# A change to a kernel

A Trainium2 kernel in Tile. Each change is traced through the code before it is run; then its result is given, and at the end why.

## The inputs

From the reference program:

~~~python
D_MODEL = 1024
BATCH = 1
SEQ = 2048
DEPTH = 1
DEC_BATCH = 8
DEC_SEQ = 4
PAST_LEN = 2048
PAGE_SIZE = 128
ATT_HEAD_DIM = 64
ATT_HEADS = (D_MODEL // 2) // ATT_HEAD_DIM
ATT_KV_HEADS = ATT_HEADS // 4
ATT_GROUP = ATT_HEADS // ATT_KV_HEADS
ATT_WIDTH = ATT_HEADS * ATT_HEAD_DIM
WINDOW = 128
NUM_BUCKETS = 32
MAX_DISTANCE = 128
HG_KEY = 128
HG_VAL = 128
HG_HEADS = (D_MODEL // 2) // HG_VAL
HG_WIDTH = HG_HEADS * HG_VAL
HG_FDIM = HG_HEADS * HG_KEY
HG_CHUNK = 64
MIX_WIDTH = ATT_WIDTH + HG_WIDTH
D_FF = ((8 * D_MODEL // 3 + 127) // 128) * 128
CONV_W = 3
RMS_EPS = 1e-6
SPLITS = (ATT_WIDTH, ATT_KV_HEADS * ATT_HEAD_DIM, ATT_KV_HEADS * ATT_HEAD_DIM,
          HG_FDIM, HG_FDIM, HG_WIDTH, HG_WIDTH)
PROJ_WIDTH = sum(SPLITS)
SPLIT_IDX = [sum(SPLITS[:i + 1]) for i in range(len(SPLITS) - 1)]
kernel_name = 'hymba_swa_sink_hgrn2_convffn_step'
_first_inputs = setup_inputs
_narrow_inputs = setup_inputs
~~~

The reference program's inputs, by name, type and shape:

~~~text
x_prompt: float32 [1, 2048, 1024]
x_sample: float32 [8, 4, 1024]
cache_k_win: float32 [1, 8, 128, 2, 64]
cache_v_win: float32 [1, 8, 128, 2, 64]
state_hgrn: float32 [1, 8, 4, 128, 128]
state_conv: float32 [1, 8, 2, 2816]
norm1_g: float32 [1, 1024]
w_in: float32 [1, 1024, 2816]
attn_sinks: float32 [1, 8]
rel_bias: float32 [32, 8]
lb_gamma: float32 [2, 512]
attn_out_g: float32 [1, 512]
hg_out_g: float32 [1, 512]
w_out: float32 [1, 1024, 1024]
norm2_g: float32 [1, 1024]
w_ffn_in: float32 [1, 1024, 5632]
conv_w: float32 [1, 3, 2816]
conv_b: float32 [1, 2816]
w_ffn_out: float32 [1, 2816, 1024]
final_g: float32 [1024]
~~~

## The kernel

This version passes the check below. Parts that the changes do not touch are left out, as marked.

~~~python
from bisect import insort
from contextlib import ExitStack, contextmanager
import numpy as np
import concourse.bass as bass
import concourse.tile as tile
from concourse import mybir
from concourse._compat import with_exitstack
F32 = mybir.dt.float32
F32R = mybir.dt.float32r
I32 = mybir.dt.int32
U8 = mybir.dt.uint8
BF16 = mybir.dt.bfloat16
AF = mybir.ActivationFunctionType
ALU = mybir.AluOpType
AX = mybir.AxisListType
P = 128
NMASK = 5 * 64 + 128
SEQ = 2048
NS = 32
KT = 8
NH = 4
DFF = 2816
NFF = DFF // P
EPS = 1e-6
NEG = -1.0e30
LEVELS = (64, 32, 16, 8, 4)
STAGES = ('vaq0123gG', 'av0q123gG', 'aqv0123gG', 'avq0123gG')
UNITS = {"v": (6, 7, 8, 9), "a": (0, 1), "q": (2, 3, 4, 5), "0": (10, 11), "1": (12, 13), "2": (14, 15), "3": (16, 17), "g": (18, 19), "G": (20, 21)}
A_ORDER = [[u for c in stages for u in UNITS[c]] for stages in STAGES]
MIX_ORDER = (4, 5, 0, 1, 2, 3, 6, 7)
XTRA = 544
QS = 2
TQ = [512, 512, 544, 512]
BLK = [[(0, 512)], [(0, 512)], [(0, 272), (272, 272)], [(0, 512)]]
TF = [512, 528]
CH = [[(0, 512)], [(0, 264), (264, 264)]]
AHEAD1 = 10
FI_ORDER = [(j, p) for j in range(AHEAD1) for p in (1, 2)]
for _j in range(NFF):
# ... lines 40 to 43 left out
NKP = NFF // 2
FO_ORDER = [(1, 5, 6, 3, 7, 2, 4), (1, 6, 7, 4, 5, 3, 2)]
V_N1, V_N2, V_NF, V_AG, V_HG, V_LB, V_CW, V_CB, V_SK, V_SR = 0, 8, 16, 24, 28, 32, 40, 106, 128, 136
V_N = 137
C_ID, C_M1 = 0, 128
C_N = 144
ENG = {mybir.EngineType.PE, mybir.EngineType.DVE, mybir.EngineType.Activation}
@with_exitstack
def hybrid_step(ctx, tc, ins, outs):
    nc = tc.nc
    LOOK, STEP, WAHEAD, FAHEAD, YAHEAD = 10, 2, 3, 6, 4
    WINDOW, GAP, AHEAD, PEN, SWITCH = 1.0, 0.2, 0.0, 8.0, 1.3
    P_EVAC, P_W, P_SIDE, P_N, P_A, P_H, P_FIN, P_START = 2.0, 1.0, 0.5, 0.8, 0.2, 0.1, 0.0, 1.5
    RESERVE = {"xx": 5}
    U_MIX = 6
    IDLE, OVER = 0.5, 0.1
    P_B = 1.0
    DGAP, SGAP = 0.5, -1.0
    NSUM, NORM, MIX = "23gG", "3gG", "G"
    clk = {"pe": 0.0, "act": 0.0, "dve": 0.0, "pool": 0.0, "sp": 0.0, "link": 0.0}
    wrote, used = {}, {}
    psum = set()
    nc.scalar.preload_act_table_set("natural_log_exp_and_others")
    table = ["e"]
    HOP = {("act", "dve"): 0.14, ("dve", "act"): 0.13, ("pe", "act"): 0.2, ("pe", "dve"): 0.2,
           ("dve", "pe"): 0.26, ("act", "pe"): 0.28}
    tiles, tracked, live, room, left = {}, {}, {}, {}, {}
    class Tile:
        def __init__(self, tag):
            self.tag, self.started, self.freed, self.closed = tag, False, False, False
            self.pend, self.writers = [], 0
    class Lane:
        def __init__(self, prio, background=False, lasting=False):
            self.q, self.tiles, self.kept = [], [], set()
            self.prio, self.background, self.lasting = prio, background, lasting
    class Op:
        def __init__(self, eng, cost, outs, srcs, fn, kind):
            self.eng, self.cost, self.outs, self.srcs, self.fn, self.kind = eng, cost, outs, srcs, fn, kind
            self.lane, self.done, self.stores = None, False, eng == "dma" and any(tiles[n].tag is not None and n not in holds for n in srcs)
    lanes = []
    ctx_lane = [None]
    class Part:
        def __init__(self, ap, part):
            self.ap, self.shape, self.dtype, self.name = ap, ap.shape, ap.dtype, f"{ap.tensor.name}#{part}"
        def bitcast(self, dt):
            p = Part(self.ap.bitcast(dt), 0)
            p.name = self.name
            return p
        def rearrange(self, *args, **kw):
            p = Part(self.ap.rearrange(*args, **kw), 0)
            p.name = self.name
            return p
    class Sub(Part):
        def __init__(self, base, ap, part):
            Part.__init__(self, ap, part)
            inside[self.name] = base.tensor.name
            holds.add(base.tensor.name)
        def __getitem__(self, key):
            s = Part.__new__(Sub)
            s.ap = self.ap[key]
            s.shape, s.dtype, s.name = s.ap.shape, s.ap.dtype, self.name
            return s
    inside, holds = {}, set()
    def plain(a):
        return a.ap if isinstance(a, Part) else a
    def names(*aps):
        return [a.name if isinstance(a, Part) else a.tensor.name for a in aps if isinstance(a, Part) or hasattr(a, "tensor")]
    def tile_of(n):
        if n not in tiles:
            tiles[n] = Tile(None)
        return tiles[n]
    def alloc(pool, shape, dt, tag, name, bufs):
        t = pool.tile(shape, dt, tag=tag, name=name, bufs=bufs)
        n = t.tensor.name
        tiles[n] = Tile(tag)
        tracked.setdefault(tag, {})[n] = tiles[n]
        live.setdefault(tag, 0)
        left.setdefault(tag, [(0.0, "pe")] * bufs)
        room[tag] = bufs
        if ctx_lane[0] is not None:
            ctx_lane[0].tiles.append(n)
        return t
    def free(n, t):
        t.freed = True
        if t.started:
            live[t.tag] -= 1
            insort(left[t.tag], max(wrote.get(n, (0.0, "pe")), used.get(n, (0.0, "pe"))))
        tracked[t.tag].pop(n, None)
    def close(*ts):
        for a in ts:
            n = a if isinstance(a, str) else a.tensor.name
            t = tiles[n]
            if t.closed:
                continue
            t.closed = True
            if not t.pend and not t.freed and t.tag is not None:
                free(n, t)
    def keep(*ts):
        ctx_lane[0].kept.update(names(*ts))
    def ready_at(op):
# ... lines 144 to 160 left out
        return t
    def note(eng, cost, outs, srcs, t):
        if eng == "dma":
            clk["sp"] += 0.48
# ... lines 165 to 191 left out
        cost = op.cost
# ... lines 193 to 218 left out
    def blocked(op):
        for n in op.srcs:
            for p in tiles[n].pend:
                if p is op or not tiles[n].writers:
                    break
                if n in p.outs:
                    return True
        for n in op.outs:
            q = tiles[n].pend
            if q and q[0] is not op:
                return True
        return False
# ... lines 231 to 274 left out
    seq = [0]
    def submit(eng, cost, outs, srcs, fn, kind=None):
        srcs = srcs + [inside[n] for n in {*outs, *srcs} if n in inside]
        for n in (*outs, *srcs):
            tile_of(n)
        op = Op(eng, cost, outs, srcs, fn, kind)
        if ctx_lane[0] is None:
            b = blockers(op)
            if b:
                work(lambda: all(p.done for p in b), {p.lane for p in b})
            work(lambda: fits(op))
            while eng == "pe" and ready_at(op) > clk["pe"] + IDLE:
                p = choose(clk["pe"], until=ready_at(op))
                if p is None:
                    break
                issue(p)
            issue(op)
            return
        seq[0] += 1
        op.seq = seq[0]
        op.lane = ctx_lane[0]
        op.lane.q.append(op)
        for n in {*outs, *srcs}:
            tiles[n].pend.append(op)
            tiles[n].writers += n in outs
# ... lines 300 to 323 left out
    def poll():
        while True:
            op = choose(clk["pe"])
            if op is None:
                return
            issue(op)
    def work(done, wanted=()):
        while not done():
            op = choose(clk["pe"], wanted)
            if op is None:
                raise RuntimeError("no lane can go on: " + str({t: (live[t], room[t]) for t in live}))
            issue(op)
    @contextmanager
    def on(lane):
        old, ctx_lane[0] = ctx_lane[0], lane
        yield
        ctx_lane[0] = old
    def lay(gen, prio=0.0, background=False):
        lane = Lane(prio, background)
        with on(lane):
            for _ in gen:
                pass
        for n in lane.tiles:
            if n not in lane.kept:
                close(n)
        if lane.q:
            lanes.append(lane)
        return lane
    def drain(*ls):
        work(lambda: not any(x.q for x in ls), ls)
    evac = Lane(P_EVAC, lasting=True)
    wlane = Lane(P_W, True, True)
    side = Lane(P_SIDE, lasting=True)
    lanes += [evac, wlane, side]
    def width_of(a):
        return int(np.prod(a.shape[1:]))
    def act(out, in_, func, claim=None, **kw):
        kind = {AF.Exp: "e", AF.Ln: "e", AF.Sigmoid: "s", AF.Silu: "u"}.get(func)
        ptrs = names(kw.get("bias"), kw.get("scale"))
        submit("act", 0.19 + 0.1 * len(ptrs) + width_of(out) / 1204,
               names(out, kw.get("accum_out"), claim),
               names(in_) + ptrs, lambda: nc.scalar.activation(plain(out), plain(in_), func, **kw), kind)
    class Vector:
        def __getattr__(self, op):
            def make(*args, **kw):
                out = kw.get("out", args[0] if args else None)
                srcs = names(*args[1:], *(v for k, v in kw.items() if k not in ("out", "accum_out")))
                rate = 957
                if op in ("tensor_copy", "tensor_scalar"):
                    src = kw.get("in0", args[1] if len(args) > 1 else None)
                    rate *= 1 if src.tensor.name in psum else 2
                ptrs = len(names(kw.get("scalar"), kw.get("scalar1"), kw.get("scalar2")))
                submit("dve", 0.15 + 0.061 * ptrs + width_of(out) / rate, names(out, kw.get("accum_out")), srcs,
                       lambda: getattr(nc.vector, op)(*map(plain, args), **{k: plain(v) for k, v in kw.items()}))
            return make
    dve = Vector()
    def fill(t, v):
        submit("pool", 0.1 + width_of(t) / 1200, names(t), [], lambda: nc.gpsimd.memset(t, v))
    def mm(out, lhsT, rhs, start, stop, more=False):
        n = width_of(out)
        m = width_of(lhsT)
        submit("pe", 0.008 + n / 2296 if lhsT.dtype == F32R else max(m, n) / 571, names(out), names(lhsT, rhs),
               lambda: nc.tensor.matmul(plain(out), lhsT=plain(lhsT), rhs=plain(rhs), start=start, stop=stop,
                                        skip_group_check=more))
    def mm_rows(outs, lhsTs, rhss, start, stop):
        def both():
            for o, a, b in zip(outs, lhsTs, rhss):
                nc.tensor.matmul(plain(o), lhsT=plain(a), rhs=plain(b), start=start, stop=stop)
        submit("pe", 0.012 + width_of(outs[0]) / 2296, names(*outs), names(*lhsTs, *rhss), both)
    def tr(out, in_, identity):
        submit("pe", 0.107, names(out), names(in_, identity), lambda: nc.tensor.transpose(out, in_, identity))
    def dma(dst, src):
        submit("dma", int(np.prod(dst.shape)) * 4 / 330e3, names(dst), names(src), lambda: nc.sync.dma_start(plain(dst), plain(src)))
    cst = ctx.enter_context(tc.tile_pool(name="cst", bufs=1))
    wp = ctx.enter_context(tc.tile_pool(name="wp", bufs=2))
    xp = ctx.enter_context(tc.tile_pool(name="xp", bufs=1))
    sp = ctx.enter_context(tc.tile_pool(name="sp", bufs=1))
    pg = ctx.enter_context(tc.tile_pool(name="pg", bufs=1, space=bass.MemoryType.PSUM))
    pm = ctx.enter_context(tc.tile_pool(name="pm", bufs=1, space=bass.MemoryType.PSUM))
    dp = ctx.enter_context(tc.tile_pool(name="dp", bufs=1, space=bass.MemoryType.DRAM))
    NX, NA, NB, NL = 53, 8, 7, 5
    NRAW, NHL = 4, 6
    def xx(shape, name, dt=F32):
        return alloc(xp, shape, dt, "xx", name, NX)
    def ta(shape, name, dt=F32):
        return alloc(xp, shape, dt, "ta", name, NA)
    def tb(shape, name, dt=F32):
        return alloc(xp, shape, dt, "tb", name, NB)
    def ld(shape, name, dt=F32):
        return alloc(xp, shape, dt, "ld", name, NL)
    def bank(pool, shape, tag, name, bufs):
        t = alloc(pool, shape, F32, tag, name, bufs)
        psum.update(names(t))
        return t
    def gbank(shape, name):
        return bank(pg, shape, "g", name, 2)
    def obank(shape, name):
        return bank(pm, shape, "o", name, 2)
    def mbank(shape, name):
        return bank(pm, shape, "m", name, 4)
    ctx.enter_context(tc.manual_schedule(engines=ENG))
    def small(shape, name, bufs=4):
        return alloc(sp, shape, F32, "s_" + name, name, bufs)
    def hilo(src, hi, lo):
        act(hi, src, AF.Copy)
        dve.tensor_tensor(out=lo, in0=src, in1=hi.bitcast(F32), op=ALU.subtract)
    order = []
    for half in range(2):
# ... lines 432 to 441 left out
    wlow = {(name, u): dp.tile([P, 1024], F32, tag=f"low_{name}{u}", name=f"low_{name}{u}")
            for name, n in (("w_in", len(A_ORDER[0])), ("w_out", KT)) for u in range(n)}
    def load_unit(i, name, u, q):
# ... lines 445 to 447 left out
        if q == 0:
            act(hi, raw, AF.Copy, claim=lo)
            dve.tensor_tensor(out=lo, in0=raw, in1=hi.bitcast(F32), op=ALU.subtract)
            dma(wlow[name, u], lo.bitcast(F32))
        else:
            dma(lo.bitcast(F32), wlow[name, u])
            act(hi, raw, AF.Copy)
        close(raw)
        return hi, lo
    def split_w(i, src, n=512):
        hl = alloc(wp, [P, 1024], F32R, "hl", f"wp{i}", NHL)
        act(hl[:, 0:n], src, AF.Copy)
        dve.tensor_tensor(out=hl[:, n:2 * n], in0=src, in1=hl[:, 0:n].bitcast(F32), op=ALU.subtract)
        return hl[:, 0:n], hl[:, n:2 * n]
    def sums_of(j):
        (_, a1, b1), _, (s2,) = wraw[j]
        dve.tensor_tensor(out=a1, in0=a1, in1=s2, op=ALU.add)
        dve.tensor_tensor(out=b1, in0=b1, in1=s2, op=ALU.subtract)
        close(s2)
    def load_fi(i, j, p):
        def raw(c):
            t = alloc(wp, [P, 1024], F32, "raw", f"wr{i}{c}", NRAW)
            parts = [Sub(t, t[:, 512 * z:512 * z + 512], z) for z in range(2)]
            for z in range(2):
                dma(parts[z], ins["w_fi"][2 * j + c][:, 512 * z:512 * z + 512])
            return t, *parts
# ... lines 474 to 510 left out
    def load_fo(i, p, k, half):
        o, n = (0, 512) if half is None else (256 * half, 256)
        raw = alloc(wp, [P, n], F32, "raw", f"wr{i}", NRAW)
        if p in (1, 2, 4):
            o += 512 * (p == 4)
            dma(raw, ins["w_fo"][k + NKP * (p != 1)][:, o:o + n])
        else:
            dma(raw, fo_sum[k][:, {5: 0, 7: 1, 3: 2, 6: 3}[p], o:o + n])
        w = split_w(i, raw, n)
        close(raw)
        return w
    fo_sum = [dp.tile([P, 4, 512], F32, tag=f"fos{k}", name=f"fos{k}") for k in range(NKP)]
# ... lines 523 to 535 left out
    def prefetch(upto):
        while wnext["load"] < min(upto, len(order)):
            i = wnext["load"]
            name, u, n = order[i]
            with on(wlane):
                if name == "fi":
                    wtiles[i] = load_fi(i, u, n)
                elif name == "fo":
                    wtiles[i] = load_fo(i, u, *n)
                else:
                    wtiles[i] = load_unit(i, name, u, n)
            wnext["load"] += 1
    def take(name, u, width):
        i = wnext["take"]
        assert order[i][:2] == (name, u), (order[i], name, u)
        ahead = WAHEAD if name[0] == "w" else FAHEAD
        prefetch(i + ahead)
        wnext["take"] += 1
        return tuple(t.rearrange("p (k f) -> p k f", f=width) for t in wtiles[i])
    def done(n=None):
        upto = wnext["take"] if n is None else wnext["done"] + n
        while wnext["done"] < upto:
            close(*names(*wtiles.pop(wnext["done"])))
            wnext["done"] += 1
    def gemm(out, terms, first=True, last=True, more=False):
        n = 3 * len(terms)
        i = 0
        for wh, wl, xh, xl in terms:
            for a, b in ((wh, xh), (wh, xl), (wl, xh)):
                mm(out, lhsT=a, rhs=b, start=(first and i == 0), stop=(last and i == n - 1), more=more)
                i += 1
                if i % STEP == 0:
                    poll()
    def tick():
        i = wnext["take"]
        prefetch(i + (WAHEAD if i < len(order) and order[i][0][0] == "w" else FAHEAD))
        poll()
    PARTS = [(0, 128), (128, 128), (256, 256)]
    xraw = []
    vec = cst.tile([P, V_N], F32, tag="vec", name="vec")
# ... lines 576 to 588 left out
    con = cst.tile([P, C_N], F32, tag="con", name="con")
    dma(con, ins["con"])
    ident = con[:, C_ID:C_ID + P]
    reset = cst.tile([P, XTRA], BF16, tag="reset", name="reset")
# ... lines 593 to 595 left out
    ones = cst.tile([P, P], F32, tag="ones", name="ones")
    fill(ones, 1.0)
    epsc = cst.tile([P, 1], F32, tag="epsc", name="epsc")
    fill(epsc, EPS)
    def rms_rstd(acc, width, dim, name, pieces):
        r = tb([P, width], f"rs_{name}")
        for o, n in pieces:
            ps = mbank([P, n], f"ss_{name}")
            mm(ps, lhsT=ones, rhs=acc[:, o:o + n], start=True, stop=True)
            act(r[:, o:o + n], ps, AF.Ln, scale=1.0 / dim, bias=epsc)
            act(r[:, o:o + n], r[:, o:o + n], AF.Exp, scale=-0.5)
        return r
    def add_square(acc, x, name):
        t = (xx if acc is None and name not in ("an", "n1 ") else tb)([P, x.shape[1]], f"sq_{name.strip()}")
        act(t, x, AF.Square)
        if acc is None:
            return t
        dve.tensor_tensor(out=acc, in0=acc, in1=t, op=ALU.add)
        close(t)
        return acc
    accs = {}
    def squares(q, key, get, n, name=None):
        acc = None
        for k in range(n):
            acc = add_square(acc, get(k), name or key)
        keep(acc)
        accs[key, q] = acc
        yield
# ... lines 624 to 639 left out
    def load_x(q, k, alloc=ld):
        t = alloc([P, TQ[q]], f"xr{q}_{k}_")
        dma(t, ins[f"x{q}"][:, k, :])
        return t
    def norm1_sum(q):
        return squares(q, "n1", lambda k: load_x(q, k), KT, name="n1 " if q == 2 else "n1")
    def norm1(q):
        xn[q] = ([], [])
        return norm_hilo(q, "n1", lambda k: load_x(q, k), KT, V_N1, 1024, xn[q], inplace=True)
# ... lines 649 to 678 left out
    lmask = cst.tile([P, NMASK], U8, tag="lmask", name="lmask")
# ... lines 680 to 690 left out
    scr = dp.tile([8, 384], F32, tag="scr", name="scr")
    bias = []
    def build_bias():
        rps = mbank([8, 384], "rps")
        mm(rps, lhsT=one_b[:, 384:392], rhs=one_b[:, :384], start=True, stop=True)
# ... lines 696 to 706 left out
        for h2 in range(4):
# ... lines 708 to 710 left out
            bt = cst.tile([P, 2, 256], F32, tag=f"bias{h2}", name=f"bias{h2}")
# ... lines 712 to 714 left out
    def bias_sample():
# ... lines 716 to 733 left out
        dve.tensor_tensor(out=bias_s[:, :, P:160].rearrange("p z (b t) -> p z b t", t=4),
                          in0=btmp.rearrange("p (z b) t -> p z b t", z=2),
                          in1=bneg.rearrange("p (z b) -> p z b", z=2).unsqueeze(3).to_broadcast([P, 2, 8, 4]), op=ALU.add)
        return bias_s
    lbt = cst.tile([P, 3, NH], F32, tag="lbt", name="lbt")
# ... lines 739 to 742 left out
    with on(side):
        dve.tensor_tensor(out=lm, in0=g0, in1=g1, op=ALU.max)
        dve.tensor_tensor(out=e0, in0=g0, in1=lm, op=ALU.subtract)
        dve.tensor_tensor(out=e1, in0=g1, in1=lm, op=ALU.subtract)
        act(e0, e0, AF.Exp)
        act(e1, e1, AF.Exp)
        dve.tensor_tensor(out=e1, in0=e0, in1=e1, op=ALU.add)
        dve.reciprocal(e1, e1)
        dve.tensor_tensor(out=lm, in0=e0, in1=e1, op=ALU.mult)
        dve.tensor_scalar(out=lbt[:, 0, :], in0=lm, scalar1=1.0e-18, scalar2=None, op0=ALU.max)
        dve.tensor_scalar(out=lbt[:, 1, :], in0=lm, scalar1=-1.0, scalar2=1.0, op0=ALU.mult, op1=ALU.add)
        dve.tensor_scalar(out=lbt[:, 2, :], in0=lm, scalar1=1.0, scalar2=None, op0=ALU.subtract)
    close(lm, e0, e1)
    ctail = cst.tile([P, NFF, 2], F32, tag="ctail", name="ctail")
    fill(ctail, 0.0)
    kprev = [None]
    vprev = [None]
# ... lines 760 to 763 left out
    def prod(q, name, u, w, src, pname):
        xh, xl = src
        for o, n in BLK[q]:
            ps = gbank([P, n], pname)
            gemm(ps, [(w[0][:, k, :], w[1][:, k, :], xh[k][:, o:o + n], xl[k][:, o:o + n]) for k in range(KT)])
            with on(evac):
                yield o, n, ps
            close(ps)
    def att_proj(q, units, st):
        T = TQ[q]
# ... lines 774 to 779 left out
        for u in units:
# ... lines 781 to 783 left out
            for o, n, ps in prod(q, "w_in", u, w, xn[q], "ga"):
                if u == 0:
                    hi, lo = kh[:, o:o + n], kl[:, o:o + n]
                    act(hi, ps, AF.Copy)
                    dve.tensor_tensor(out=lo, in0=ps, in1=hi.bitcast(F32), op=ALU.subtract)
                    if q in (QS, 3) and o + n == T:
                        dve.tensor_copy(st["kraw"], ps[:, n - st["kraw"].shape[1]:n])
                elif u == 1:
                    act(vt[:, o:o + n], ps, AF.Copy)
                else:
                    act(qo[:, u - 2, o:o + n], ps, AF.Copy, scale=0.125)
            if u == 5:
                lay(attention(q, st), P_A)
                close(kh, kl, vt, qo)
                if st["kraw"] is not None:
                    close(st["kraw"])
            done()
            tick()
    def attention(q, st):
        (kh, kl), vt, qo = st["k"], st["vt"], st["qo"]
        kj = kprev[0]
        vp = []
        def pad_v(src):
            vtp = mbank([P, P], "vtp")
            tr(vtp, src, ident)
            v = xx([P, 8, 64], "vpad", F32R)
            fill(v.bitcast(F32), 0.0)
            src = vtp.rearrange("p (a d) -> p a d", a=2)
            act(v[:, 0:4:3, :], src, AF.Copy)
            dve.tensor_tensor(out=v[:, 4:8:3, :], in0=src, in1=v[:, 0:4:3, :].bitcast(F32), op=ALU.subtract)
            return v
        if kj is not None:
            for t, s in zip(kj, (kh, kl)):
                dve.tensor_copy(t[:, P:256], s[:, 0:P].bitcast(F32))
        vlast = pad_v(vprev[0]) if q else None
        if q:
            close(vprev[0])
        qhl = {}
        def split_q(j):
            qh, ql = tb([P, 4, P], "qh", F32R), tb([P, 4, P], "ql", F32R)
            hilo(qo[:, :, j * P:(j + 1) * P], qh, ql)
            qhl[j] = (qh, ql)
        split_q(0)
        vp.append(pad_v(vt[:, 0:P]))
        yield
        def scores(j, hp):
            has = not (q == 0 and j == 0)
            nk = 256 if has else P
            if j == 0:
                kc = kj if has else (kh[:, 0:P], kl[:, 0:P])
            else:
                kc = (kh[:, (j - 1) * P:(j + 1) * P], kl[:, (j - 1) * P:(j + 1) * P])
            vb = [vlast if j == 0 else vp[j - 1], vp[j]] if has else [vp[j]]
            qh, ql = qhl[j]
            rows = [slice(64 * kv, 64 * kv + 64) for kv in range(2)]
            mx = small([P, 4], "mx", 2)
            ngm = small([P, 4], "ngm", 2)
            den = small([P, 4], "den", 2)
            es = small([P, 4], "es", 2)
            sps_ = [mbank([P, 2, nk], "sps") for _ in range(2)]
            for c2 in range(2):
                c = 2 * hp + c2
                for i, (a, b) in enumerate(((qh, kc[0]), (qh, kc[1]), (ql, kc[0]))):
                    mm_rows([t[:, c2, :] for t in sps_], [a[r, c, :] for r in rows], [b[r, :] for r in rows],
                            start=(i == 0), stop=(i == 2))
            pt = [ta([P, 2, nk], "pp") for _ in range(2)]
            for c2 in range(2):
                for kv in range(2):
                    sink = V_SK + 4 * kv + 2 * hp + c2
                    dve.tensor_tensor_reduce(out=pt[kv][:, c2, :], in0=sps_[kv][:, c2, :],
                                             in1=bias[2 * kv + hp][:, c2, 256 - nk:256], scale=1.0,
                                             scalar=vec[:, sink:sink + 1], op0=ALU.add, op1=ALU.max,
                                             accum_out=mx[:, 2 * kv + c2:2 * kv + c2 + 1])
            dve.tensor_scalar(out=ngm, in0=mx, scalar1=-1.0, scalar2=None, op0=ALU.mult)
            sinks = vec[:, V_SK:V_SK + 8].rearrange("p (v h c) -> p h v c", v=2, h=2)[:, hp]
            dve.tensor_tensor(out=es.rearrange("p (v c) -> p v c", v=2), in0=sinks,
                              in1=mx.rearrange("p (v c) -> p v c", v=2), op=ALU.subtract)
            act(es, es, AF.Exp)
            for c in range(4):
                act(pt[c // 2][:, c % 2, :], pt[c // 2][:, c % 2, :], AF.Exp, bias=ngm[:, c:c + 1],
                    accum_out=den[:, c:c + 1])
            return j, hp, pt, vb, nk, den, es
        def scale(u):
            j, hp, pt, vb, nk, den, es = u
            dve.tensor_tensor(out=den, in0=den, in1=es, op=ALU.add)
            dve.reciprocal(den, den)
            for c in range(4):
                p_ = pt[c // 2][:, c % 2, :]
                dve.tensor_scalar(out=p_, in0=p_, scalar1=den[:, c:c + 1], scalar2=None, op0=ALU.mult)
            return j, hp, pt, vb, nk
        opsd = {}
        def flip(u, kb):
            j, hp, pt, vb, nk = u
            tp = mbank([P, 4, P], "tp")
            for c in range(4):
                tr(tp[:, c, :], pt[c // 2][:, c % 2, kb * P:(kb + 1) * P], ident)
            th = tb([P, 4, P], "th", F32R)
            tl = tb([P, 4, P], "tl", F32R)
            act(th, tp, AF.Copy)
            dve.tensor_tensor(out=tl, in0=tp, in1=th.bitcast(F32), op=ALU.subtract)
            return u, kb, th, tl
        def values(f):
            (j, hp, pt, vb, nk), kb, th, tl = f
            last = nk // P - 1
            if hp == 0 and kb == 0:
                opsd[j] = obank([P, 4, P], "ops")
            ops = opsd[j][:, 2 * hp:2 * hp + 2, :].rearrange("p a d -> p (a d)")
            vf = vb[kb].rearrange("p a d -> p (a d)")
            for kv in range(2):
                vh, vl = vf[:, P * kv:P * kv + P], vf[:, 256 + P * kv:256 + P * kv + P]
                for i, (a, b) in enumerate(((vh, th), (vh, tl), (vl, th))):
                    mm(ops, lhsT=a, rhs=b[:, 2 * kv:2 * kv + 2, :].rearrange("p a d -> p (a d)"),
                       start=(kv == 0 and kb == 0 and i == 0), stop=(kv == 1 and kb == last and i == 2))
            if hp == 1 and kb == last:
                act(qo[:, :, j * P:(j + 1) * P], opsd.pop(j), AF.Copy)
        prev = None
        pend = None
        for j in range(4):
            for hp in range(2):
                if pend is not None:
                    values(pend)
                if prev is not None:
                    pend = flip(prev, 0)
                cur = scores(j, hp)
                yield
                if pend is not None:
                    values(pend)
                    pend = flip(prev, 1) if prev[4] > P else None
                prev = scale(cur)
                if hp == 1 and j < 3:
                    split_q(j + 1)
                    vp.append(pad_v(vt[:, (j + 1) * P:(j + 2) * P]))
# ... lines 916 to 918 left out
        if q < 3:
# ... lines 920 to 922 left out
            keep(*kprev[0])
            for t, s in zip(kprev[0], (kh, kl)):
                dve.tensor_copy(t[:, 0:P], s[:, 384:512].bitcast(F32))
            vprev[0] = alloc(sp, [P, P], F32, "vlast", "vlast", 1)
# ... lines 927 to 954 left out
    def attention_sample(qo, kraw, vt, bias_s):
        dma(outs["nks"], kraw)
        dma(outs["nvs"], vt[:, 512:544])
        qbd = xx([P, 8, 4, 2, 4], "qbd")
        fill(qbd, 0.0)
        for kv in range(2):
            r = slice(64 * kv, 64 * kv + 64)
            dve.tensor_copy(qbd[r, :, :, kv, :], qo[r, :, 512:544].rearrange("p c (b t) -> p b t c", t=4))
        ck, cv = [], []
        for z in range(2):
# ... lines 965 to 1008 left out
        ops = obank([P, 8, 4, 2, 4], "opss")
# ... lines 1010 to 1014 left out
        for kv in range(2):
# ... lines 1016 to 1018 left out
    def val_proj(q):
        xh, xl = xn[q]
        vh = [xx([P, 512], f"vh{q}{j}") for j in range(4)]
# ... lines 1022 to 1024 left out
        for g in range(2):
# ... lines 1026 to 1047 left out
            tick()
        vhs[q] = vh
    def bview(t, b, w=512):
        return t[:, :w].rearrange("p (n two b) -> p n two b", two=2, b=b)
    def head_proj(q, h):
        T = TQ[q]
# ... lines 1054 to 1056 left out
        for o, n, ps in prod(q, "w_in", 0, w, xn[q], "gf"):
            act(sg[:, o:o + n], ps, AF.Copy)
        done()
        tick()
        w = take("w_in", 11 + 2 * h, P)
        for o, n, ps in prod(q, "w_in", 0, w, xn[q], "gq"):
# ... lines 1063 to 1072 left out
    def gate_pair(q, h):
        T = TQ[q]
        raw = xx([P, T], "graw")
        w = take("w_in", 18 + h, P)
        for o, n, ps in prod(q, "w_in", 0, w, xn[q], "gg"):
            act(raw[:, o:o + n], ps, AF.Copy)
        done()
        tick()
        w = take("w_in", 19 + h, P)
        g = xx([P, T], "gate")
        for i, (o, n, ps) in enumerate(prod(q, "w_in", 0, w, xn[q], "gg")):
            act(g[:, o:o + n], ps, AF.Sigmoid)
            if i == 0:
                sg = tb([P, T], "gsg")
                act(sg, raw, AF.Sigmoid)
            dve.scalar_tensor_tensor(out=g[:, o:o + n], in0=ps, scalar=vec[:, V_HG + h + 1:V_HG + h + 2],
                                     in1=g[:, o:o + n], op0=ALU.mult, op1=ALU.mult)
        with on(side):
            dve.scalar_tensor_tensor(out=raw, in0=raw, scalar=vec[:, V_HG + h:V_HG + h + 1], in1=sg,
                                     op0=ALU.mult, op1=ALU.mult)
            for i, t in enumerate((raw, g)):
                m = mixt[q, 4 + h + i]
                dve.tensor_tensor(out=m, in0=m, in1=t, op=ALU.mult)
# ... lines 1096 to 1098 left out
    def hgrn(q, h, sg, qs):
        T = TQ[q]
        vh = vhs[q]
        lbc, oml, nml = lbt[:, 0, h:h + 1], lbt[:, 1, h:h + 1], lbt[:, 2, h:h + 1]
        cb = xx([P, T], "cb")
# ... lines 1104 to 1106 left out
        kk = sg
        act(kk, sg, AF.Identity, scale=nml, bias=oml)
        A = xx([P, 4, P], "amat")
        fill(A, 0.0)
        yield
        ek, eq = ta([P, T], "ek"), ta([P, T], "eq")
        f4 = [t.rearrange("p (n f) -> p n f", f=4) for t in (eq, cb)]
        dve.tensor_tensor(out=f4[0], in0=f4[1], in1=f4[1][:, :, 1:2].to_broadcast([P, T // 4, 4]), op=ALU.subtract)
        act(ek, eq, AF.Exp, scale=-1.0)
        act(eq, eq, AF.Exp)
        dve.tensor_tensor(out=ek, in0=ek, in1=kk, op=ALU.mult)
        dve.tensor_tensor(out=eq, in0=eq, in1=qs, op=ALU.mult)
        ps = mbank([P, 4, P], "lps0")
        for c in range(4):
            mm(ps[:, c, :], lhsT=ek[:, c * P:(c + 1) * P], rhs=eq[:, c * P:(c + 1) * P], start=True, stop=True)
        dve.copy_predicated(out=A, mask=lmask[:, 320:448].unsqueeze(1).to_broadcast([P, 4, P]), data=ps)
        smp = hgrn_sample(h, ek, eq, vh) if q == QS else iter(())
        next(smp, None)
        lev = {}
        def level(b):
            e = ta([P, 512], "lev")
            ev, cv_, qv, kv_ = bview(e, b), bview(cb, b), bview(qs, b), bview(kk, b)
            n = 512 // (2 * b)
            dve.tensor_tensor(out=ev, in0=cv_, in1=cv_[:, :, 0:1, b - 1:b].to_broadcast([P, n, 2, b]), op=ALU.subtract)
            act(ev[:, :, 1, :], ev[:, :, 1, :], AF.Exp)
            act(ev[:, :, 0, :], ev[:, :, 0, :], AF.Exp, scale=-1.0)
            lev[b] = e
        def level2(b):
            ev, qv, kv_ = bview(lev[b], b), bview(qs, b), bview(kk, b)
            dve.tensor_tensor(out=ev[:, :, 1, :], in0=ev[:, :, 1, :], in1=qv[:, :, 1, :], op=ALU.mult)
            dve.tensor_tensor(out=ev[:, :, 0, :], in0=ev[:, :, 0, :], in1=kv_[:, :, 0, :], op=ALU.mult)
        def pairs(b):
            r0 = P - b
            ps = mbank([r0, 4, 64], "lps")
            for c in range(4):
                l = lev[b][:, c * P:(c + 1) * P]
                mm(ps[:, c, :], lhsT=l[:, :r0], rhs=bview(l, b, P)[:, :, 1, :], start=True, stop=True)
            li = LEVELS.index(b)
            m = lmask[:r0, 64 * li:64 * li + 64].rearrange("p (n b) -> p n b", b=b)
            dve.copy_predicated(out=A[:r0].rearrange("p c (n two b) -> p c n two b", two=2, b=b)[:, :, :, 1, :],
                                mask=m.unsqueeze(1).to_broadcast([r0, 4, 64 // b, b]),
                                data=ps.rearrange("p c (n b) -> p c n b", b=b))
        for b in LEVELS:
            level(b)
            level2(b)
            pairs(b)
            yield
        cb4 = cb[:, :512].rearrange("p (c t) -> p c t", t=P)
        ke = ta([P, T], "ke")
        dve.tensor_tensor(out=ke[:, :512].rearrange("p (c t) -> p c t", t=P), in0=cb4[:, :, P - 1:P].to_broadcast([P, 4, P]),
                          in1=cb4, op=ALU.subtract)
        if q == QS:
            cs8 = cb[:, 512:544].rearrange("p (b t) -> p b t", t=4)
            dve.tensor_tensor(out=ke[:, 512:544].rearrange("p (b t) -> p b t", t=4),
                              in0=cs8[:, :, 3:4].to_broadcast([P, 8, 4]), in1=cs8, op=ALU.subtract)
        act(ke, ke, AF.Exp)
        ebl = small([P, 12], "ebl")
# ... lines 1164 to 1170 left out
        dve.tensor_tensor(out=qe, in0=qe, in1=qs, op=ALU.mult)
        ktp = mbank([P, 4, P], "ktp")
        for c in range(4):
            tr(ktp[:, c, :], ke[:, c * P:(c + 1) * P], ident)
        kt = tb([P, 4, P], "kt")
        act(kt, ktp, AF.Copy)
        yield
        ups = mbank([P, 4, P], "ups")
        hv = slice(h * P, (h + 1) * P)
        for c in range(4):
            mm(ups[:, c, :], lhsT=kt[:, c, :], rhs=vh[c][:, hv], start=True, stop=True)
        ss = [state[h]]
        sm = ta([P, 3, P], "smid")
        for c in range(4):
            S = ss[-1]
# ... lines 1186 to 1193 left out
        yield
        ops = obank([P, 4, P], "oph")
        for c in range(4):
            mm(ops[:, c, :], lhsT=vh[c][:, hv], rhs=A[:, c, :], start=True, stop=ss[c] is None)
            if ss[c] is not None:
                mm(ops[:, c, :], lhsT=ss[c], rhs=qe[:, c * P:(c + 1) * P], start=False, stop=True)
        osq = tb([P, T], "osq")
        act(osq[:, :512], ops.rearrange("p c t -> p (c t)"), AF.Square)
        pcs = [(0, 512)]
        if q == 3:
# ... lines 1204 to 1214 left out
        keep(t)
        dve.tensor_tensor(out=t[:, :512], in0=ops.rearrange("p c t -> p (c t)"), in1=r[:, :512], op=ALU.mult)
        if q == QS:
            dve.tensor_tensor(out=t[:, 512:544], in0=ops_s, in1=r[:, 512:544], op=ALU.mult)
        for _ in smp:
            yield
    def hgrn_sample(h, ek, eq, vh):
        w = slice(512, 544)
        hv = slice(h * P, (h + 1) * P)
        vs = vh[4]
        ps = mbank([NS, NS], "lpss")
        mm(ps, lhsT=ek[:, w], rhs=eq[:, w], start=True, stop=True)
        A = small([NS, NS], "amats", 2)
        fill(A, 0.0)
        dve.copy_predicated(out=A, mask=lmask[0:NS, 320:320 + NS], data=ps)
        ke, qe, ebl = yield
        tps = mbank([NS, P], "ktps")
        tr(tps, ke[:, w], ident)
        kt = ta([NS, P], "kts")
        act(kt, tps, AF.Copy)
        s0 = [ld([P, 4, P], "s0") for _ in range(2)]
        for z in range(2):
            dma(s0[z], ins["st"][:, h, 4 * z:4 * z + 4, :])
        ops_s = mbank([P, NS], "ophs")
        mm(ops_s, lhsT=vs[:, hv], rhs=A, start=True, stop=False)
        for z in range(2):
            for b in range(4):
                bb = 4 * z + b
                mm(ops_s[:, 4 * bb:4 * bb + 4], lhsT=s0[z][:, b, :],
                                 rhs=qe[:, 512 + 4 * bb:516 + 4 * bb], start=False, stop=(bb == 7))
        yield ops_s
        for z in range(2):
            vm = ta([NS, 4, P], "vm")
            dve.tensor_tensor(out=vm, in0=vs[:, hv].unsqueeze(1).to_broadcast([NS, 4, P]),
                              in1=bm[:, 4 * z:4 * z + 4].unsqueeze(2).to_broadcast([NS, 4, P]), op=ALU.mult)
            yield
            ups = mbank([P, 4, P], "upss")
            mm(ups.rearrange("p b v -> p (b v)"), lhsT=kt, rhs=vm.rearrange("p b v -> p (b v)"),
                             start=True, stop=True)
            for b in range(4):
                dve.scalar_tensor_tensor(out=s0[z][:, b, :], in0=s0[z][:, b, :], scalar=ebl[:, 4 + 4 * z + b:5 + 4 * z + b],
                                         in1=ups[:, b, :], op0=ALU.mult, op1=ALU.add)
            dma(outs["nss"][:, h, 4 * z:4 * z + 4, :], s0[z])
    bm = cst.tile([NS, 8], F32, tag="bm", name="bm")
# ... lines 1259 to 1285 left out
    def split_mix(q):
        mh, ml = mhl[q] = ([], [])
        for k in MIX_ORDER:
            t = mixt.pop((q, k))
            mh.append(xx([P, TQ[q]], f"mh{q}{k}", F32R))
            act(mh[-1], t, AF.Copy)
            ml.append(xx([P, TQ[q]], f"ml{q}{k}", F32R))
            keep(mh[-1], ml[-1])
            dve.tensor_tensor(out=ml[-1], in0=t, in1=mh[-1].bitcast(F32), op=ALU.subtract)
            close(t)
            yield
    x1d = [[[dp.tile([P, TF[h]], F32, tag=f"x1d{h}{c}{u}", name=f"x1d{h}{c}{u}") for u in range(KT)] for c in range(2)]
           for h in range(2)]
    yd = [[[dp.tile([P, TF[h]], F32, tag=f"yd{h}{c}{j}", name=f"yd{h}{c}{j}") for j in range(NFF)] for c in range(2)]
          for h in range(2)]
    xs1 = cst.tile([P, KT, 16], F32, tag="xs1", name="xs1")
    def mixer_out(q, ahead=None):
# ... lines 1303 to 1305 left out
        T, F = TQ[q], TF[half]
# ... lines 1307 to 1339 left out
    def norm2(q):
        half, c = q // 2, q % 2
        F = TF[half]
# ... lines 1343 to 1347 left out
        ops = xops.setdefault(half, {})
        def normal(k):
            dve.scalar_tensor_tensor(out=h[k], in0=h[k], scalar=vec[:, V_N2 + k:V_N2 + k + 1], in1=r,
                                     op0=ALU.mult, op1=ALU.mult)
        def split(p, k, src):
            hi, lo = ((ta if p == 6 else xx)([P, F], f"{z}_x{half}{p}{k}_", F32R) for z in ("hi", "lo"))
            keep(hi, lo)
            hilo(src, hi, lo)
            ops.setdefault(p, []).append((hi, lo))
# ... lines 1357 to 1386 left out
    early_d = [[[dp.tile([P, n], F32, tag=f"early{h}{j}{z}", name=f"early{h}{j}{z}") for z, n in enumerate((TF[h], 514 + 24 * h))]
                for j in range(AHEAD1)] for h in range(2)]
    def ffn_in(half, after=None):
        F, pieces = TF[half], CH[half]
        ops = xops.pop(half)
# ... lines 1392 to 1395 left out
        def samples(a):
            return a[:, 514:538].rearrange("p (b t) -> p b t", t=6)
# ... lines 1398 to 1415 left out
        def spill(j):
            d = st[j]
            for z, key in enumerate(("t1", ("a", 0))):
                t = d.pop(key)
                dma(early_d[half][j][z], t)
                close(t)
        def fetch(j):
            d = st[j]
            d["t1"] = xx([P, F], "ft1")
            d["a", 0] = ld([P, 514 + 24 * half], "fa")
            for z, key in enumerate(("t1", ("a", 0))):
                dma(d[key], early_d[half][j][z])
# ... lines 1428 to 1441 left out
        def put(j, c, s):
            dma(yd[half][c][j], s)
# ... lines 1444 to 1521 left out
    CHAIN = {1: 0, 6: 0, 7: 0, 4: 0, 5: 1, 3: 1, 2: 2}
    TO = {1: (0, 0), 2: (0, 0), 6: (0, 1), 3: (0, 1), 4: (1, 0), 7: (1, 1), 5: (1, 1)}
    def ffn_out(half, after=None):
# ... lines 1525 to 1531 left out
        def load(r, c, k):
            t = y[r, c, k] = xx([P, F], f"y{r}{c}{k}_")
            dma(t, yd[half][c][k + NKP * r])
            return t
        def make(p, k):
            def sub(out, a, b, op=ALU.subtract):
                dve.tensor_tensor(out=out, in0=a, in1=b, op=op)
                return out
# ... lines 1540 to 1580 left out
        def ymake(upto):
            while ynext["make"] < min(upto, len(todo)):
                with on(lane):
                    make(*todo[ynext["make"]])
                ynext["make"] += 1
        acc_ = {}
        total = {}
        def accumulators(r, c):
            if (r, c) in total:
                return
            total[r, c] = ts = [(ta if c == r else xx)([P, F], f"x1o{half}{r}{c}{m}") for m in range(4)]
            for m in range(4):
                dma(ts[m], x1d[half][c][4 * r + m])
        last = {TO[p]: p for p in seq}
        whole = {}
        def add(p, m, z, ps):
            (r, c), (o, n) = TO[p], pieces[z]
            t = total[r, c][m]
            dve.tensor_tensor(out=t[:, o:o + n], in0=t[:, o:o + n], in1=ps, op=ALU.add)
        def square(p, m):
            r, c = TO[p]
            if last[r, c] == p:
                with on(side):
                    accs["nf", c] = add_square(accs.get(("nf", c)), total[r, c][m], "nf")
                whole[c] = whole.get(c, 0) + 1
                if whole[c] == KT and (half or c == 0):
                    lay(final(half, c, total[0, c] + total[1, c]), P_FIN if half == 0 else P_N)
        nz = len(pieces)
        banks = {}
        def new_banks(p, ms):
            for m in ms:
                if alternate:
                    pool = (gbank, gbank, obank, obank)[m] if p == 1 else mbank
                    banks[CHAIN[p], m] = [pool([P, F], "fo")]
                else:
                    banks[CHAIN[p], m] = [(gbank, obank, mbank, mbank)[m]([P, n], "fo") for _, n in pieces]
# ... lines 1617 to 1654 left out
    def final(half, c, ts):
        F = TF[half]
# ... lines 1657 to 1668 left out
    for half in range(2):
# ... lines 1670 to 1673 left out
        if half == 1:
            work(lambda: not any("bias0" in n for x in lanes for op in x.q for n in op.srcs))
            cst_s[0] = cst.tile([P, NFF, 8, 2], F32, tag="bias0", name="cst_s")
# ... lines 1677 to 1682 left out
        def along(j, p):
            if half == 0 and j >= 3 and (p == 7 or p == 3 and j < 6):
                lay(sum_fo(*sums.pop(0)), P_FIN)
            if j == NFF - 1 and p in (5, 7, 4):
                if not outputs:
                    gen = ffn_out(half, ahead)
                    outputs.extend((gen, next(gen)))
                outputs[1]((5, 7, 4).index(p) + 1)
        def ahead(p):
            if half == 0 and p == 7:
                lay(norm1_sum(2), P_N)
            if half == 0 and p == 4:
                lay(norm1(2), P_N)
# ... lines 1696 to 1700 left out
def _buckets(n):
    n = np.maximum(n, 0)
    nf = np.maximum(n, 1).astype(np.float32)
    large = 16 + (np.log(nf / np.float32(16)) / np.float32(np.log(8.0)) * np.float32(16)).astype(np.int32)
    return np.where(n < 16, n, np.minimum(large, 31))
# ... lines 1706 to 1731 left out
    return con, lm, onehot.astype(np.float32), msk, sel, bm, np.ascontiguousarray(np.eye(P, dtype=np.float32)[::-1])
def _tile_k(w):
    k = w.shape[0] // P
    return w.reshape(k, P, w.shape[1]).transpose(1, 0, 2).reshape(P, -1)
def _layout(i):
# ... lines 1737 to 1745 left out
    qh, fh, ih, gh = (w[:, 768 + 512 * j:1280 + 512 * j] for j in range(4))
# ... lines 1747 to 1756 left out
    rows = [np.concatenate([wo[64 * c:64 * c + 64], wo[256 + 64 * c:320 + 64 * c]], 0) for c in range(4)]
# ... lines 1758 to 1770 left out
    def col(v):
        return v.reshape(-1, P).T
    cw = i["conv_w"][0]
    lb = i["lb_gamma"]
    a["vec"] = np.ascontiguousarray(np.concatenate(
        [col(i["norm1_g"][0]), col(i["norm2_g"][0]), col(i["final_g"]), agp, col(i["hg_out_g"][0]),
         col(lb[0]), col(lb[1]), col(cw[0]), col(cw[1]), col(cw[2]), col(i["conv_b"][0]),
         np.broadcast_to(sink[None, :], (P, 8)), np.tile(sink, 16)[:, None]], 1))
# ... lines 1779 to 1787 left out
OUTS = {
# ... lines 1789 to 1793 left out
def _unlayout(o):
    y = [o[f"y{q}"][:, :, :512] for q in range(4)] + [o[f"y{q}"][:, :, 512:] for q in (2, 3)]
    y = np.concatenate(y, 2).transpose(2, 1, 0).reshape(SEQ + NS, 1024)
    def kv(t):
        return t.T.reshape(1, 1, P, 2, 64)
    def kvs(c, n):
        return np.concatenate([c, n.T.reshape(8, 4, P)], 1).reshape(1, 8, P, 2, 64)
# ... lines 1801 to 1808 left out
def kernel(**inputs):
# ... lines 1810 to 1813 left out
    ins = {n: nc.dram_tensor("in_" + n, a.shape, mybir.dt.from_np(a.dtype), kind="ExternalInput").ap()
           for n, a in arrays.items()}
    outs = {n: nc.dram_tensor("out_" + n, s, F32, kind="ExternalOutput").ap() for n, s in OUTS.items()}
# ... lines 1817 to 1823 left out
~~~

## The check

Each version is built for the chip and then run in the instruction-level simulator with its race detector on. The run must end, and the outputs must be finite and agree with the reference within bounds. A version can fail by a data race, a semaphore race, a deadlock, NaN or inf, wrong values, a read of memory that it has not written, or a refusal by the build. The simulator fills memory that was never written with NaN and refuses most reads of bytes that still belong to an earlier tile. Tile gives a tile its slot at its first write; tiles of one tag take their slots in the order in which the code first writes them, while other ready work may be reordered; a deadlock over slots is found when the kernel is built.

## Change 1, to the kernel above

~~~diff
--- before.py
+++ after.py
@@ -24,7 +24,7 @@
 EPS = 1e-6
 NEG = -1.0e30
 LEVELS = (64, 32, 16, 8, 4)
-STAGES = ('vaq0123gG', 'av0q123gG', 'aqv0123gG', 'avq0123gG')
+STAGES = ('vaq0123gG', 'aqv0123gG', 'aqv0123gG', 'avq0123gG')
 UNITS = {"v": (6, 7, 8, 9), "a": (0, 1), "q": (2, 3, 4, 5), "0": (10, 11), "1": (12, 13), "2": (14, 15), "3": (16, 17), "g": (18, 19), "G": (20, 21)}
 A_ORDER = [[u for c in stages for u in UNITS[c]] for stages in STAGES]
 MIX_ORDER = (4, 5, 0, 1, 2, 3, 6, 7)
@@ -385,11 +385,12 @@
         submit("pe", 0.008 + n / 2296 if lhsT.dtype == F32R else max(m, n) / 571, names(out), names(lhsT, rhs),
                lambda: nc.tensor.matmul(plain(out), lhsT=plain(lhsT), rhs=plain(rhs), start=start, stop=stop,
                                         skip_group_check=more))
-    def mm_rows(outs, lhsTs, rhss, start, stop):
-        def both():
-            for o, a, b in zip(outs, lhsTs, rhss):
+    def mm_tiles(cost, products):
+        def issue_all():
+            for o, a, b, start, stop in products:
                 nc.tensor.matmul(plain(o), lhsT=plain(a), rhs=plain(b), start=start, stop=stop)
-        submit("pe", 0.012 + width_of(outs[0]) / 2296, names(*outs), names(*lhsTs, *rhss), both)
+        outs, srcs = ([n for p in products for n in names(*p[i])] for i in (slice(0, 1), slice(1, 3)))
+        submit("pe", cost, list(dict.fromkeys(outs)), list(dict.fromkeys(srcs)), issue_all)
     def tr(out, in_, identity):
         submit("pe", 0.107, names(out), names(in_, identity), lambda: nc.tensor.transpose(out, in_, identity))
     def dma(dst, src):
@@ -806,11 +807,8 @@
         def pad_v(src):
             vtp = mbank([P, P], "vtp")
             tr(vtp, src, ident)
-            v = xx([P, 8, 64], "vpad", F32R)
-            fill(v.bitcast(F32), 0.0)
-            src = vtp.rearrange("p (a d) -> p a d", a=2)
-            act(v[:, 0:4:3, :], src, AF.Copy)
-            dve.tensor_tensor(out=v[:, 4:8:3, :], in0=src, in1=v[:, 0:4:3, :].bitcast(F32), op=ALU.subtract)
+            v = tb([P, P], "vkey")
+            act(v, vtp, AF.Copy)
             return v
         if kj is not None:
             for t, s in zip(kj, (kh, kl)):
@@ -841,11 +839,9 @@
             den = small([P, 4], "den", 2)
             es = small([P, 4], "es", 2)
             sps_ = [mbank([P, 2, nk], "sps") for _ in range(2)]
-            for c2 in range(2):
-                c = 2 * hp + c2
-                for i, (a, b) in enumerate(((qh, kc[0]), (qh, kc[1]), (ql, kc[0]))):
-                    mm_rows([t[:, c2, :] for t in sps_], [a[r, c, :] for r in rows], [b[r, :] for r in rows],
-                            start=(i == 0), stop=(i == 2))
+            mm_tiles(0.2 + 6 * (0.012 + nk / 2296), [
+                (sps_[kv][:, c2, :], a[rows[kv], 2 * hp + c2, :], b[rows[kv], :], i == 0, i == 2)
+                for c2 in range(2) for i, (a, b) in enumerate(((qh, kc[0]), (qh, kc[1]), (ql, kc[0]))) for kv in range(2)])
             pt = [ta([P, 2, nk], "pp") for _ in range(2)]
             for c2 in range(2):
                 for kv in range(2):
@@ -877,23 +873,16 @@
             tp = mbank([P, 4, P], "tp")
             for c in range(4):
                 tr(tp[:, c, :], pt[c // 2][:, c % 2, kb * P:(kb + 1) * P], ident)
-            th = tb([P, 4, P], "th", F32R)
-            tl = tb([P, 4, P], "tl", F32R)
+            th = tb([P, 4, P], "th")
             act(th, tp, AF.Copy)
-            dve.tensor_tensor(out=tl, in0=tp, in1=th.bitcast(F32), op=ALU.subtract)
-            return u, kb, th, tl
+            return u, kb, th
         def values(f):
-            (j, hp, pt, vb, nk), kb, th, tl = f
+            (j, hp, pt, vb, nk), kb, th = f
             last = nk // P - 1
             if hp == 0 and kb == 0:
                 opsd[j] = obank([P, 4, P], "ops")
-            ops = opsd[j][:, 2 * hp:2 * hp + 2, :].rearrange("p a d -> p (a d)")
-            vf = vb[kb].rearrange("p a d -> p (a d)")
-            for kv in range(2):
-                vh, vl = vf[:, P * kv:P * kv + P], vf[:, 256 + P * kv:256 + P * kv + P]
-                for i, (a, b) in enumerate(((vh, th), (vh, tl), (vl, th))):
-                    mm(ops, lhsT=a, rhs=b[:, 2 * kv:2 * kv + 2, :].rearrange("p a d -> p (a d)"),
-                       start=(kv == 0 and kb == 0 and i == 0), stop=(kv == 1 and kb == last and i == 2))
+            mm_tiles(0.48, [(opsd[j][64 * kv:64 * kv + 64, 2 * hp:2 * hp + 2, :], vb[kb][:, 64 * kv:64 * kv + 64],
+                             th[:, 2 * kv:2 * kv + 2, :], kb == 0, kb == last) for kv in range(2)])
             if hp == 1 and kb == last:
                 act(qo[:, :, j * P:(j + 1) * P], opsd.pop(j), AF.Copy)
         prev = None
@@ -1116,10 +1105,12 @@
         act(eq, eq, AF.Exp)
         dve.tensor_tensor(out=ek, in0=ek, in1=kk, op=ALU.mult)
         dve.tensor_tensor(out=eq, in0=eq, in1=qs, op=ALU.mult)
-        ps = mbank([P, 4, P], "lps0")
-        for c in range(4):
-            mm(ps[:, c, :], lhsT=ek[:, c * P:(c + 1) * P], rhs=eq[:, c * P:(c + 1) * P], start=True, stop=True)
-        dve.copy_predicated(out=A, mask=lmask[:, 320:448].unsqueeze(1).to_broadcast([P, 4, P]), data=ps)
+        ps = mbank([P, 4, 64], "lps0")
+        mm_tiles(0.48, [(ps[r:r + 64, c, :], ek[:, c * P + r:c * P + r + 64], eq[:, c * P + r:c * P + r + 64], True, True)
+                        for c in range(4) for r in (0, 64)])
+        for r in (0, 64):
+            dve.copy_predicated(out=A[r:r + 64, :, r:r + 64], data=ps[r:r + 64],
+                                mask=lmask[r:r + 64, 320 + r:384 + r].unsqueeze(1).to_broadcast([64, 4, 64]))
         smp = hgrn_sample(h, ek, eq, vh) if q == QS else iter(())
         next(smp, None)
         lev = {}
@@ -1138,9 +1129,9 @@
         def pairs(b):
             r0 = P - b
             ps = mbank([r0, 4, 64], "lps")
-            for c in range(4):
-                l = lev[b][:, c * P:(c + 1) * P]
-                mm(ps[:, c, :], lhsT=l[:, :r0], rhs=bview(l, b, P)[:, :, 1, :], start=True, stop=True)
+            ls = [lev[b][:, c * P:(c + 1) * P] for c in range(4)]
+            mm_tiles(0.48, [(ps[r:min(r + 32, r0), c, :].rearrange("p (n b) -> p n b", b=b), l[:, r:min(r + 32, r0)],
+                             bview(l, b, P)[:, :, 1, :], True, True) for c, l in enumerate(ls) for r in range(0, r0, 32)])
             li = LEVELS.index(b)
             m = lmask[:r0, 64 * li:64 * li + 64].rearrange("p (n b) -> p n b", b=b)
             dve.copy_predicated(out=A[:r0].rearrange("p c (n two b) -> p c n two b", two=2, b=b)[:, :, :, 1, :],
~~~

### Trace

1. The diff, hunk by hunk.
- H1: stage string of quarter 1 becomes 'aqv0123gG'; this alters `A_ORDER[1]` and the weight order.
- H2: `mm_rows` is replaced by `mm_tiles`, which issues a list of matmuls as one scheduled op, with names deduplicated.
- H3: `pad_v` returns a plain F32 [128,128] tile `vkey` under tag "tb" (NB = 7) instead of an F32R tile under "xx" (NX = 53); the fill and the subtract go.
- H4: the score matmuls into `sps_` (tag "m") go through one `mm_tiles`.
- H5: `flip` drops `tl`; `th` becomes F32. `values` writes `opsd[j]` (tag "o") by 64-partition halves with F32 operands.
- H6: `lps0` becomes [128,4,64], eight 64-column matmuls, two `copy_predicated` into `A`.
- H7: `pairs` splits each matmul into 32-partition outputs in `lps`.

2. H1. Does 'aqv' break an ordering? `A_ORDER` is derived from `STAGES`, and `take` asserts `order[i][:2] == (name, u)`. The same nine stages appear. `attention` is laid at `u == 5` and needs `k`, `vt`, `qo` from 'a' and 'q', both done by then. The mixer loop is left out. The effect on the printed lines is that attention for quarter 1 starts earlier, with other tiles live beside it.

3. H2. `slice(0, 1)` gives the output, `slice(1, 3)` gives lhsT and rhs; `names(*p[i])` covers all of them. Every tile touched is registered in `pend`, so `blocked` orders the op as before. `mm_rows` has no other printed caller.

4. H4. Order: c2, then i, then kv, identical to the old nested loop with `mm_rows`. Trip c2=0: i=0 start on `sps_[0]`, `sps_[1]`; i=2 stop. Trip c2=1: start clears the bank's bits after group c2=0 has ended, and data stays. Row tiles 0:64 and 64:128 write two different live tiles, so two banks. With nk=256 each tile is 2×256×4 = 2048 B, one bank.

5. H5, PSUM flags. `opsd[j]` is 4×128×4 = 2048 B, one bank. For hp=0, kb=0: kv=0 writes partitions 0:64, columns 0:256, start; kv=1 writes partitions 64:128, start. Does the second start clear the first group's bits? The Trainium skill, "PSUM — Partial Sum Buffer", gives the zero region as the bank times the quadrants written, and groups in different quadrants as independent: kv=0 owns quadrants 0–1, kv=1 owns 2–3. kb=1 then adds with start false. The loop runs flip(prev,0), values, flip(prev,1), values at the top of the next trip, before any kb=0 of hp=1, so the hp=1 start (columns 256:512) comes after hp=0 has stopped. For q=0, j=0, last=0 and start and stop coincide. Both matmuls contract over all 128 partitions, so they are column tiles, not row tiles, of one bank.

6. H5, values. Old `v`: slots 0 and 3 held hi of kv0 and kv1, so lhsT for kv=0 was [v0|0] and for kv=1 [0|v1]; kv0 landed on partitions 0:64, kv1 on 64:128. New lhsT `vb[kb][:, 64*kv:64*kv+64]` is [128 keys, 64], output on `64*kv:64*kv+64`: same placement. `th` index c = 2·kv + c2 matches `pt[c // 2][:, c % 2]`. Output [64,2,128] and rhs [128,2,128] agree in shape, 256 columns. All four column groups on all 128 partitions are written before `act(qo..., opsd.pop(j))`. Both operands are F32 in SBUF; `vkey` is fully written by `act(v, vtp, AF.Copy)`, so the removed fill leaves no gap.

7. H3, slots of "tb". `lay` closes lane tiles at its end, so a tile frees after its last pending op. Lane order for q≥1: `vlast` (1), `qh0`, `ql0` (3), `vp0` (4). Trip (0,0): scores. Trip (0,1): flip th (5), scores(0,1) ends `qh0`, `ql0` (3), values ends th (2), flip kb=1 th (3), `split_q(1)` (5), `vp1` (6): live are `vlast`, `vp0`, th, `qh1`, `ql1`, `vp1`. Trip (1,0): values frees th (5), flip(prev=(0,1), 0) th (6), values uses `vlast` last and frees it with th (4), flip (5). Trip (1,1): values, flip, scores frees q1 (`vp0`, `vp1`, th), then th, `qh2`, `ql2`, `vp2`: 6 again. Last, j=3: no split, at most 5. Peak 6 of 7.

8. The same count for the old code: th, tl, qh, ql = 4 of 7. The peak therefore rises by two, and the v tiles hold their slots across two j trips. One slot remains for `hgrn` (`kt`, `osq`, `rs_`), `gate_pair` (`gsg`) and `add_square`. Can a lane hold two or more slots while waiting on something behind attention? For `q == QS`, `osq` and `rs_` can be live together, but they end without needing attention except through shared tags such as "m" and "xx". `fits`, `choose` and `safe`, which decide admission and the "no lane can go on" error, are left out. The printed lines show tightness, not a cycle. All "tb" tiles here are ≤ 2048 B, below the 544×4 = 2176 B that `rs_` sets, so no space grows.

9. H6. For c=0, r=0: lhsT `ek[:, 0:64]`, rhs `eq[:, 0:64]`, output `ps[0:64, 0, :]`; r=64: columns 64:128 to `ps[64:128, 0, :]`; last c=3, r=64: columns 448:512. Every element of `ps` is written, each with start and stop, nothing accumulates. The copies cover only the diagonal 64-blocks of `A`, mask columns 320+r to 384+r on rows r to r+64, the matching diagonal part of the old mask. Was the dropped off-diagonal part ever selected? `eq` is referenced within groups of 4 (`f4[1][:, :, 1:2]`), so the product is meaningful only inside 4-blocks, and `LEVELS` 64 to 4 supply all wider pairs; the mask values are left out. `A` is zero-filled first.

10. H6, operands of the r=64 copy: `A`, `ps`, `lmask` all start at partition 64; one PSUM input, one SBUF mask, same quadrant. The two copies are neighbours on VectorE and write disjoint partitions.

11. H7. b=64: r0=64, r=0,32. b=32: r0=96, r=0,32,64. b=16: r0=112, last piece 96:112. b=8: 96:120. b=4: 96:124. Output starts are 0/32/64/96, which the Trainium skill, "TensorE: Matmul & The Clock Gate", lists as tile positions, the column coming from the output's start partition. rhs [128, 64/b, b] matches the rearranged output [m, 64/b, b]. All r0 partitions and 4×64 columns are written before `copy_predicated`. Each start clears only bits; data of other c stays. The page's note on an unsupported quadrant 3 concerns the `xbus_sel` table, and the same page measures a 4×4 packing working. It also warns that neuron-cc refuses a tile position that differs from the operands' starts; `plain` passes the sliced views unchanged.

12. Forecast. No printed line gives a certain fault. Possible ones, in order: exhaustion of "tb" at build (6 of 7, admission unseen), then a build refusal of F32 column tiles at partition 96, or a refusal of two open groups in one bank without `skip_group_check`. The riskiest new access is the half-partition accumulation in `opsd[j]`, closed by `64 * kv:64 * kv + 64` with `kb == 0, kb == last`, which keeps each group in its own quadrants. A pass is expected.

Verdict before the run: it passes the check (chance of passing: 62 in 100).

### Result

The version passed the check.

## Why change 1 passed

A near version read memory that it had not written, or went out of bounds:

~~~text
RuntimeError: Attempt to read data for psum tensor lps0_1241 (id: 64) accessed memory that's potentially conflicting with
  - bps_398 (line 116, id: 7)
  - sps_992 (line 116, id: 25)
  - vtp_1008 (line 116, 
~~~

From that version to this one:

~~~diff
--- before.py
+++ after.py
@@ -1106,8 +1106,10 @@
         dve.tensor_tensor(out=ek, in0=ek, in1=kk, op=ALU.mult)
         dve.tensor_tensor(out=eq, in0=eq, in1=qs, op=ALU.mult)
-        ps = mbank([P, 4, P], "lps0")
-        mm_tiles(0.45, [(ps[r:r + 32, c, r:r + 32], ek[:, c * P + r:c * P + r + 32], eq[:, c * P + r:c * P + r + 32], True, True)
-                        for c in range(4) for r in range(0, P, 32)])
-        dve.copy_predicated(out=A, mask=lmask[:, 320:448].unsqueeze(1).to_broadcast([P, 4, P]), data=ps)
+        ps = mbank([P, 4, 64], "lps0")
+        mm_tiles(0.48, [(ps[r:r + 64, c, :], ek[:, c * P + r:c * P + r + 64], eq[:, c * P + r:c * P + r + 64], True, True)
+                        for c in range(4) for r in (0, 64)])
+        for r in (0, 64):
+            dve.copy_predicated(out=A[r:r + 64, :, r:r + 64], data=ps[r:r + 64],
+                                mask=lmask[r:r + 64, 320 + r:384 + r].unsqueeze(1).to_broadcast([64, 4, 64]))
         smp = hgrn_sample(h, ek, eq, vh) if q == QS else iter(())
         next(smp, None)
@@ -1128,16 +1130,7 @@
             r0 = P - b
             ps = mbank([r0, 4, 64], "lps")
-            if b == 64:
-                for c in range(4):
-                    l = lev[b][:, c * P:(c + 1) * P]
-                    mm(ps[:, c, :], lhsT=l[:, :r0], rhs=bview(l, b, P)[:, :, 1, :], start=True, stop=True)
-            else:
-                m = max(1, 16 // b)
-                w = m * b
-                mm_tiles(0.45 if b < 32 else 0.32, [
-                    (ps[2 * i * w:min(2 * i * w + 32, r0), c, i * w:(i + 1) * w].rearrange("p (n b) -> p n b", b=b),
-                     lev[b][:, c * P + 2 * i * w:c * P + min(2 * i * w + 32, r0)],
-                     bview(lev[b][:, c * P:(c + 1) * P], b, P)[:, i * m:(i + 1) * m, 1, :], True, True)
-                    for c in range(4) for i in range(64 // w)])
+            ls = [lev[b][:, c * P:(c + 1) * P] for c in range(4)]
+            mm_tiles(0.48, [(ps[r:min(r + 32, r0), c, :].rearrange("p (n b) -> p n b", b=b), l[:, r:min(r + 32, r0)],
+                             bview(l, b, P)[:, :, 1, :], True, True) for c, l in enumerate(ls) for r in range(0, r0, 32)])
             li = LEVELS.index(b)
             m = lmask[:r0, 64 * li:64 * li + 64].rearrange("p (n b) -> p n b", b=b)
~~~

The place most open to breaking is `lps0` in `hgrn`: matmuls that write sub-blocks of a PSUM tile, followed by a masked copy. The rule comes from the check and the message: most reads of bytes still belonging to an earlier tile are refused, and here the mask did not excuse the read.

The near version keeps `ps = mbank([P, 4, P], "lps0")` but writes only `ps[r:r + 32, c, r:r + 32]`: 16 blocks of 32×32, 16,384 of 65,536 elements. Its `copy_predicated(..., data=ps)` names the whole tile. The other three quarters still hold what earlier "m" tiles left, which matches the message: `lps0_1241` against `bps_398`, `sps_992`, `vtp_1008`.

This version shrinks the tile to `[P, 4, 64]` and writes `ps[r:r + 64, c, :]` for r in (0, 64): 8 blocks of 64×64, 32,768 of 32,768 elements. Each copy reads `ps[r:r + 64]`, all written. The original was protected by full `ps[:, c, :]` writes.

For b below 64 the near `pairs` also writes at most one w-column strip per partition range and is likely a second such read (not run); this version writes `ps[r:min(r + 32, r0), c, :]` in full. On a chip, unselected stale elements would likely not reach `A`; not run.

The trace in hindsight. Step 9 decided it: "Every element of `ps` is written"; step 11 did the same for `lps`. One clause of step 7 is false: at j=3 the count is not at most 5, since trip (3,0) holds `vp1`, `vp2`, `vp3`, `qh3`, `ql3` and th, which is 6; only trip (3,1) stays at 5, and the peak of 6 stands. The "tb" peak recounts to 6 of 7 (`vlast`, `vp0`, th, `qh1`, `ql1`, `vp1`), old peak 4, on use order within the lane. Step 2 rested on the left-out mixer loop, step 8 on `fits`, `choose` and `safe`, step 9 on left-out mask values. The result settles, for build and simulator, that "tb" does not run out, that outputs starting at partition 96 and two open groups in `opsd[j]` are accepted, and that the dropped off-diagonal blocks were not needed. Chip behaviour: not run.

To carry over. When one matmul into a PSUM tile is split into sub-block matmuls, count the elements written against the full access pattern of the reader's `data` operand; a `copy_predicated` mask does not shrink the read that the simulator checks.
